# A change to a kernel

A Trainium2 kernel in raw Bass. Each change is traced through the code before it is run; then its result is given, and at the end why.

## The inputs

From the reference program:

~~~python
D_MODEL = 1024
BATCH = 1
SEQ = 512
DEPTH = 2
GRID_W = 64
CTX_LEN = 256
N_MIXERS = 3
N_MOD = 9
D_FF = 2816
EPS = 1e-6
N_FOURIER_GROUPS = 4
D_CONV = D_MODEL
CONV_K = 31
N_HEADS = 16
HEAD_DIM = D_MODEL // N_HEADS
WIN_R = 8
WIN_C = 16
Q_BLOCK_C = 16
K_BAND_C = 32
N_COL_BLOCKS = GRID_W // Q_BLOCK_C
NEG_INF = -1e30
N_LAYERS_A = len(range(0, DEPTH, N_MIXERS))
N_LAYERS_B = len(range(1, DEPTH, N_MIXERS))
N_LAYERS_C = len(range(2, DEPTH, N_MIXERS))
kernel_name = "hybrid_fnet_conformer_natten_prefix_dit"
_drawn_inputs = setup_inputs
def setup_inputs(seed: int = 0) -> dict:
    key = jax.random.key(seed)
    ks = jax.random.split(key, 24)
    D = D_MODEL
    def nrm(k, shape, s):
        return jax.random.normal(k, shape, jnp.float32) * s
    return {
        "x": nrm(ks[0], (BATCH, SEQ, D), 1.0),
        "c": nrm(ks[1], (BATCH, D), 1.0),
        "ctx": nrm(ks[2], (BATCH, CTX_LEN, D), 1.0),
        "c_ctx": nrm(ks[3], (D,), 1.0),
        "w_mod": nrm(ks[4], (DEPTH, D, N_MOD * D), 0.5 * D ** -0.5),
        "b_mod": nrm(ks[5], (DEPTH, N_MOD * D), 0.02),
        "w_ff_in": nrm(ks[6], (DEPTH, 2, D, 2 * D_FF), D ** -0.5),
        "w_ff_out": nrm(ks[7], (DEPTH, 2, D_FF, D), D_FF ** -0.5),
        "fnet_w_out": nrm(ks[8], (N_LAYERS_A, D, D), D ** -0.5),
        "fnet_b_out": nrm(ks[9], (N_LAYERS_A, D), 0.02),
        "conv_w_in": nrm(ks[10], (N_LAYERS_B, D, 2 * D_CONV), D ** -0.5),
        "conv_b_in": nrm(ks[11], (N_LAYERS_B, 2 * D_CONV), 0.02),
        "conv_w_dw": nrm(ks[12], (N_LAYERS_B, CONV_K, D_CONV), CONV_K ** -0.5),
        "conv_b_dw": nrm(ks[13], (N_LAYERS_B, D_CONV), 0.02),
        "conv_ln_g": 1.0 + nrm(ks[14], (N_LAYERS_B, D_CONV), 0.02),
        "conv_ln_b": nrm(ks[15], (N_LAYERS_B, D_CONV), 0.02),
        "conv_w_out": nrm(ks[16], (N_LAYERS_B, D_CONV, D), D_CONV ** -0.5),
        "conv_b_out": nrm(ks[17], (N_LAYERS_B, D), 0.02),
        "na_w_qkv": nrm(ks[18], (N_LAYERS_C, D, 3 * D), D ** -0.5),
        "na_q_gain": 1.0 + nrm(ks[19], (N_LAYERS_C, HEAD_DIM), 0.02),
        "na_k_gain": 1.0 + nrm(ks[20], (N_LAYERS_C, HEAD_DIM), 0.02),
        "na_rpb": nrm(ks[21], (N_LAYERS_C, N_HEADS, 2 * WIN_R - 1, 2 * WIN_C - 1), 0.1),
        "na_w_o": nrm(ks[22], (N_LAYERS_C, D, D), D ** -0.5),
    }
def setup_inputs(seed=0):
    import zlib
    import numpy as np
    out = dict(_drawn_inputs(seed))
    spreads = {}
    factors = {'fnet_b_out': 8.0,
     'conv_b_in': 8.0,
     'conv_b_dw': 8.0,
     'conv_ln_g': 8.0,
     'conv_ln_b': 8.0,
     'conv_b_out': 8.0}
    for name, (base, spread) in spreads.items():
        noise = np.random.default_rng([zlib.crc32(name.encode()), seed]).standard_normal(out[name].shape)
        drawn = base * np.exp(spread * noise) if base else spread * noise
        out[name] = __import__('jax').numpy.asarray(drawn.astype(out[name].dtype))
    for name, factor in factors.items():
        out[name] = (out[name] * factor).astype(out[name].dtype)
    return out
~~~

## The kernel

This version passes the check below. Parts that the changes do not touch are left out, as marked.

~~~python
from contextlib import ExitStack
import numpy as np
import concourse.bass as bass
from concourse import mybir
F32 = mybir.dt.float32
F32R = mybir.dt.float32r
ALU = mybir.AluOpType
ACT = mybir.ActivationFunctionType
P = 128
EPS = 1e-6
N_GROUPS = 4
def hybrid_backbone(nc, x, c, w_mod, b_mod, w_ff_in, w_ff_out, fnet_w_out, fnet_b_out, conv_w_in,
                    conv_b_in, conv_w_dw, conv_b_dw, conv_ln_g, conv_ln_b, conv_w_out, conv_b_out,
                    dft_pair, dft_tail, out):
    T = x.shape[1]
    D = x.shape[2]
    KD = D // P
    TC = T // P
    FF = w_ff_out.shape[2]
    NI = FF // (2 * P)
    TAPS = conv_w_dw.shape[1]
    HALO = TAPS // 2
    NV = 9
    MU = 512
    UC = MU // P
    NMU = NV * D // MU
    GW = D // N_GROUPS
    assert T == 512 and D == 1024 and FF == NI * 2 * P and NI % 2 == 1 and GW == 2 * P
    HEAD = 4
    ROWS = 2 * NMU
    HEAD_ROW = ROWS - HEAD
    FF_UNIT0 = [HEAD, HEAD + NI + 1, HEAD + 2 * (NI + 1), None]
    UNIT_STEPS = [NI - 1, NI - 1, 2 * NMU - FF_UNIT0[2] - 2]
    LOOP_STEPS = [4, 4, 2, 4]
    assert NI == 11 and UNIT_STEPS[2] == 6
# ... lines 36 to 39 left out
    POOL_TAPS = [list(range(e, e + p)) for e, p in SPLIT]
    DVE_TAPS = [list(range(e + p, TAPS)) for e, p in SPLIT]
    assert sum(e - NE for e, _ in SPLIT) <= 13
    def before(ch, taps, less=0):
# ... lines 44 to 46 left out
    FF_PHASE = [FFA, FFB, FFC, FFD]
# ... lines 48 to 55 left out
    for ph, f in ((FFA, 0), (FNET, None), (FFB, 1), (FFC, 2), (CONV, None), (FFD, 3)):
        nxt = ph + 1
        if f is not None:
# ... lines 59 to 74 left out
    PAIR = {FFA: 0, FNET: NI, FFB: NI + 3, FFC: 2 * NI + 3, CONV: 3 * NI + 3, FFD: 3 * NI + 9}
    TAIL = {FFA: 0, FNET: NI, FFB: NI + 1, FFC: 2 * NI + 1, FFD: 3 * NI + 1}
    HB = {"x": 0, FFA: KD}
# ... lines 78 to 84 left out
    NORM_PROJ = {2: FNET, 6: CONV}
    HALF_ADDS = KD - 2
    HT = T // 2
    HALF = [slice(0, HT), slice(HT, T)]
    def last_round_h(f):
        return HB[FF_PHASE[f]] + KD * (NI - 1)
    def h_ready(n, hf, o):
        if n in NORM_FF:
            return last_round_h(NORM_FF[n]) + KD * hf + o + 1
        first = HB[NORM_PROJ[n]]
        return first + o + 1 if o < KD - 2 else first + KD - 2 + 2 * hf + (o - KD + 2) + 1
    MOD_CALLS = [(0, 2, 0), (2, 4, HEAD), (4, NI + 3, HEAD + 2), (NI + 3, NI + 5, NI + 5),
                 (NI + 5, 2 * NI + 4, NI + 7), (2 * NI + 4, 2 * NMU - 2, 2 * NI + 6)]
    MOD_T_BANK = [0, 6, 0, 6, 0, 0]
    GATE_MOD = [3, 5, 6, 7]
# ... lines 100 to 102 left out
    OUT_ORDER = [(2 * hf + t, half) for hf in range(2) for half in range(2) for t in range(2)]
    OUT_BY_ACT = [0, 1, 2, 3, 5, 7]
    ctx = ExitStack()
    with ctx:
        def sb(name, shape, dt=F32):
            return ctx.enter_context(nc.sbuf_tensor(name, shape, dt))
        def sem(name):
            return ctx.enter_context(nc.semaphore(name))
        h = sb("h", [P, KD, T])
        a_hi = sb("a_hi", [P, KD, T], F32R)
        a_lo = sb("a_lo", [P, KD, T], F32R)
        p_hi = sb("p_hi", [P, 2, 2, T], F32R)
        p_lo = sb("p_lo", [P, 2, 2, T], F32R)
# ... lines 116 to 119 left out
        raw_mod = sb("raw_mod", [P, 2, 4, MU])
        mod_acc = sb("mod_acc", [P, MU])
        mod_acc_hi = sb("mod_acc_hi", [P, MU], F32R)
        mod_acc_lo = sb("mod_acc_lo", [P, MU], F32R)
        tmp_a = sb("tmp_a", [P, 2, T])
        tmp_b = sb("tmp_b", [P, 2, T])
        tmp_c = sb("tmp_c", [P, 2, T])
        sq_sum = sb("sq_sum", [P, T])
        u_pad = sb("u_pad", [P, 3, T + 2 * HALO])
# ... lines 129 to 139 left out
        silu_c = sb("silu_c", [P, KD])
# ... lines 141 to 145 left out
        table_dummy = sb("table_dummy", [P, 1])
        vec_rows = tmp_c[0:64, 1, 0:P]
        bmod_rows = tmp_c[0:NV * KD, 0, 0:2 * P].rearrange("k (l p) -> k l p", l=2)
        wdw_rows = raw_down[0:TAPS, 0:KD]
        y_conv = raw_mod[:].rearrange("p a b n -> p (a b) n")
        y_hi = p_hi[:].rearrange("p a b n -> p (a b) n")
        y_lo = p_lo[:].rearrange("p a b n -> p (a b) n")
        extra_taps = [tmp_b[:].rearrange("p a n -> p (a n)")[:, m * P:(m + 1) * P] for m in range(8)]
        extra_taps += [mod_acc[:, m * P:(m + 1) * P] for m in range(4)] + [tap_last[:]]
        pool_acc = tmp_c
        pool_term = raw_down[:].rearrange("p a n -> p (a n)").rearrange("p (s n) -> p s n", s=TERMS)
        diag = tmp_b[:, 0].rearrange("p (t n) -> p t n", t=TC)
        x_rows = raw_mod[:].rearrange("p a b n -> p (a b n)").rearrange("p (t d) -> p t d", t=TC)
        out_rows = [raw_pair[s][:].rearrange("p a b n -> p (a b n)").rearrange("p (t d) -> p t d", t=TC)
                    for s in range(2)]
        slot_rows = [raw_pair[s][:].rearrange("p a b n -> p (a b n)").rearrange("p (k n) -> p k n", k=KD)
                     for s in range(2)]
        head_rows = [slot_rows[1], slot_rows[1], slot_rows[0], raw_mod[:].rearrange("p a b n -> p (a b) n")]
        C_COL, B_IN, B_DW, LN_G, LN_B, B_OUT, B_FNET = 0, 8, 24, 32, 40, 48, 56
        ps = [ctx.enter_context(nc.psum_tensor(f"bank{b}", [P, 512], F32)) for b in range(8)]
        TOK_BANK, RSTD_BANK, MEAN_BANK, MOD_BANK, Y_SUM_BANK = 4, 5, 6, 7, 7
        HEAD_BANK = {2: 2, 3: 3}
        HALF_BANK = {1: (3, 5), 2: (4, 5), 3: (3, 5), 4: (3, 5), 6: (4, 5)}
        def tok_bank(n, hf):
            return ps[HALF_BANK[n][hf]][:, 0:2]
        def half_tmp(k):
# ... lines 172 to 177 stand in the diff
        s_x_in = sem("x_loaded")
        s_head_in = [sem(f"head_half_loaded{n}") for n in range(2 * HEAD)]
        s_pair_in = [sem(f"pair_loaded{s}") for s in range(2)]
        s_down_in = sem("down_loaded")
        s_mod_in = [sem(f"mod_half_loaded{n}") for n in range(2)]
        s_out = sem("out_stored")
        s_const = sem("constants_ready")
        s_c_t = sem("c_transposed")
        s_vec_t = sem("vec_transposed")
        s_vec = sem("vec_ready")
        s_silu_c = sem("silu_c_ready")
        s_take = sem("chunk_for_h_ready")
        s_h = sem("h_chunk_updated")
# ... lines 191 to 196 stand in the diff
        s_mod_split = sem("mod_split_ready")
        s_mod_sum = sem("mod_summed")
        s_mod_row = sem("mod_rows_updated")
        s_mod_t = sem("mod_transposed")
        s_mod = sem("mod_ready")
        s_gate = sem("gate_ready")
        s_gu = sem("gate_up_ready")
        s_silu = sem("silu_ready")
        s_prod = sem("product_ready")
        s_p_hi = sem("p_hi_ready")
        s_p = sem("p_ready")
        s_center = sem("centered_ready")
        s_sq = sem("square_ready")
        s_sq_sum = sem("squares_added")
        s_tok = sem("token_sums")
        s_std = sem("token_std")
        s_rstd = sem("token_rstd")
        s_diag = sem("diag_ready")
        s_rb = sem("rstd_broadcast")
        s_t = sem("normed_ready")
        s_a_hi = sem("a_hi_ready")
        s_a_full = sem("a_full_ready")
        s_a = sem("a_ready")
        s_half_sq = [sem(f"half_square_ready{hf}") for hf in range(2)]
        s_half_add = [sem(f"half_squares_added{hf}") for hf in range(2)]
# ... lines 222 to 263 left out
        def _(sp):
# ... lines 265 to 283 left out
            def mod_unit(layer, col):
                v = w_mod[layer].rearrange("(k p) n -> p k n", p=P)
                return [v[:, 4 * half:4 * half + 4, bass.ds(col, MU)] for half in range(2)]
            def mod_loads(unit, layer, col):
                for half, src in enumerate(mod_unit(layer, col)):
                    sp.wait_ge(s_mod_mac, unit * 8 - 24 + 4 * (half + 1))
                    sp.dma_start(raw_mod[:, half], src).then_inc(s_mod_in[half], 16)
            for t in range(TC):
                sp.dma_start(x_rows[:, t], x[0, t * P:(t + 1) * P, :]).then_inc(s_x_in, 16)
            def head_load(unit):
                for half, src in enumerate(mod_unit(0, unit * MU)):
                    sp.dma_start(head_rows[unit][:, 4 * half:4 * half + 4], src).then_inc(
                        s_head_in[2 * unit + half], 16)
# ... lines 297 to 300 left out
            sp.wait_ge(s_mod_mac, KD)
# ... lines 302 to 305 left out
            for half, src in enumerate(mod_unit(0, HEAD * MU)):
                sp.dma_start(raw_mod[:, half], src).then_inc(s_mod_in[half], 16)
            sp.wait_ge(s_mod_mac, 2 * KD)
# ... lines 309 to 311 left out
            def ff_step(f, i, unit, layer, col, load_up):
                if load_up is not None:
# ... lines 314 to 322 left out
                if unit is not None:
                    mod_loads(unit, layer, col)
            def feed_forward(f, next_pairs):
                first = PAIR[FF_PHASE[f]]
                u0 = FF_UNIT0[f]
                if u0 is not None:
                    layer, j0 = layer_unit(u0 + 1)
                    ff_step(f, 0, u0 + 1, layer, j0 * MU, lambda: ff_pair(f, 2, first + 2))
                    layer, j0 = layer_unit(u0 + 2)
                    mod_loads(u0 + 2, layer, j0 * MU)
                    layer, j0 = layer_unit(u0 + 3)
                else:
                    ff_step(f, 0, None, 0, 0, lambda: ff_pair(f, 2, first + 2))
                def step(i, odd, with_unit):
                    load_up = lambda: ff_pair(f, i + 2, first + 3 + odd)
                    if with_unit:
                        ff_step(f, i, i + (u0 + 2), layer, i * MU + (j0 - 1) * MU, load_up)
# ... lines 340 to 344 left out
                for i in range(1 + 2 * LOOP_STEPS[f], NI - 2):
                    step(i, (i - 1) % 2, i < UNIT_STEPS[f])
                for n, i in enumerate((NI - 2, NI - 1)):
                    load_up = next_pairs[n] if next_pairs else None
                    if f < 2:
                        unit = u0 + 2 + i
# ... lines 351 to 381 left out
            for n, (t, half) in enumerate(OUT_ORDER):
                sp.wait_ge(s_out_row, n + 1)
                sp.dma_start(out[0, t * P:(t + 1) * P, half * 512:(half + 1) * 512],
                             out_rows[0][:, t, half * 512:(half + 1) * 512]).then_inc(s_out, 16)
            sp.wait_ge(s_out, 16 * 2 * TC)
        @block.gpsimd
        def _(pool):
            pool.memset(ident[:], 0.0).then_inc(s_const, 1)
            pool.memset(ones[:], 1.0).then_inc(s_const, 1)
            pool.memset(mean_w[:], 1.0 / D).then_inc(s_const, 1)
            pool.memset(eps_col[:], EPS).then_inc(s_const, 1)
            pool.memset(u_pad[:], 0.0).then_inc(s_const, 1)
            pool.memset(ones_r[:].bitcast(F32), 1.0).then_inc(s_const, 1)
            pool.memset(mod_rows[:], 0.0).then_inc(s_const, 1)
            pool.wait_ge(s_const, 7)
            pool.affine_select(out=ident[:], in_=ident[:], compare_op=ALU.not_equal, fill=1.0, base=0,
                               pattern=[[-1, P]], channel_multiplier=1).then_inc(s_const, 1)
            def square_add(n, hf, o):
                hs, r = HALF[hf], HN.index(n)
                pool.wait_ge(s_half_sq[hf], KD * r + o + 1)
                if o == 1:
                    pool.tensor_tensor(sq_sum[:, hs], tmp_a[:, 0, hs], tmp_a[:, 1, hs],
                                       ALU.add).then_inc(s_half_add[hf], 1)
                else:
                    pool.wait_ge(s_half_add[hf], HALF_ADDS * r + o - 1)
                    pool.tensor_tensor(sq_sum[:, hs], sq_sum[:, hs], tmp_a[:, o % 2, hs],
                                       ALU.add).then_inc(s_half_add[hf], 1)
            def ff_square_adds(n):
                for hf in range(2):
                    for o in range(1, KD - 1):
                        square_add(n, hf, o)
            def project_square_adds(n):
                for o in range(1, KD - 2):
                    for hf in range(2):
# ... lines 416 to 424 stand in the diff
                acc = pool_acc[:, ch % 2]
                for j in range(len(POOL_TAPS[ch]) - 1):
                    term = before(ch, POOL_TAPS) + j + 1
                    pool.wait_ge(s_term, term + 1)
                    if j == 0:
                        if ch >= 2:
                            pool.wait_ge(s_tap, before(ch - 2, DVE_TAPS) + 2)
                        pool.tensor_tensor(acc, pool_term[:, (term - 1) % TERMS], pool_term[:, term % TERMS],
                                           ALU.add).then_inc(s_pool_tap, 1)
                    else:
                        pool.wait_ge(s_pool_tap, adds)
                        pool.tensor_tensor(acc, acc, pool_term[:, term % TERMS], ALU.add).then_inc(s_pool_tap, 1)
                    adds += 1
            project_square_adds(6)
        @block.scalar
        def _(act):
            def pair_hi(unit, pair, j):
                b = unit[0]
                act.wait_ge(s_pair_in[pair % 2], 32 * (pair // 2 + 1))
                act.activation(w_hi[b][:], raw_pair[pair % 2][:, :, j, :], ACT.Copy).then_inc(s_w_hi[b], 1)
            def down_hi(b, loads):
                act.wait_ge(s_down_in, loads)
                act.activation(w_hi[b][:], raw_down[:], ACT.Copy).then_inc(s_w_hi[b], 1)
            def mod_hi(unit, sum_before=False):
                act.wait_ge(s_mod_mac, unit * 8 + 8)
                if sum_before:
                    act.wait_ge(s_mod_sum, unit)
                act.activation(mod_acc_hi[:], mod_acc[:], ACT.Copy).then_inc(s_mod_hi, 1)
# ... lines 453 to 498 left out
            def ff_norm(n, layer, v, next_hi_unit, among=None):
# ... lines 500 to 512 left out
                if among is None:
# ... lines 514 to 550 left out
            def gated(f, i, ch, par):
                silu(f, i, ch)
                product_hi(f, i, ch, par)
# ... lines 554 to 556 left out
            def product_hi(f, i, ch, par):
                act.wait_ge(s_prod, i * 2 + (2 * NI * f + ch + 1))
                act.activation(p_hi[:, par, ch], tmp_b[:, ch], ACT.Copy).then_inc(s_p_hi, 1)
            def next_hi(f, i, ch, par):
                pair = PAIR[FF_PHASE[f]] + par + 1
                act.wait_ge(s_pair_in[pair % 2], (i - par) * 16 + 32 * (pair // 2 + 1))
                b = UP[f][ch][0]
                act.activation(w_hi[b][:], raw_pair[pair % 2][:, :, ch, :], ACT.Copy).then_inc(s_w_hi[b], 1)
            def ff_step(f, i, par, unit, last_step, next_unit):
# ... lines 566 to 569 left out
                if unit is not None and sum_first:
                    mod_hi(unit, sum_before=True)
                gated(f, i, 0, par)
                if last_step:
                    down_hi(DOWN_LAST[f][0], 16 * (TAIL[FF_PHASE[f]] + NI))
                else:
                    next_hi(f, i, 0, par)
                if unit is not None and not sum_first:
                    mod_hi(unit)
                gated(f, i, 1, par)
                if not last_step:
                    next_hi(f, i, 1, par)
                elif next_unit is not None:
                    pair_hi(next_unit[0], next_unit[1], 0)
            def feed_forward(f, next_unit):
                u0 = FF_UNIT0[f]
# ... lines 586 to 588 left out
                if u0 is not None:
                    mod_hi(u0 - 2)
# ... lines 591 to 593 left out
                if u0 is not None:
                    mod_hi(u0 - 1, sum_before=True)
                def step(i, par, with_unit):
                    ff_step(f, i, par, i + (u0 - 1) if with_unit else None, isinstance(i, int) and i == NI - 1,
# ... lines 598 to 602 left out
                for i in range(2 + 2 * LOOP_STEPS[f], NI):
                    step(i, i % 2, f < 3 and i <= UNIT_STEPS[f])
# ... lines 605 to 612 left out
            act.activation(silu_c[:], ps[MOD_BANK][:, C_COL:C_COL + KD], ACT.Silu).then_inc(s_silu_c, 1)
# ... lines 614 to 616 left out
            act.wait_ge(s_mod, 2)
# ... lines 618 to 661 left out
            for ch in range(KD):
# ... lines 663 to 669 left out
                for j, tap in enumerate(POOL_TAPS[ch]):
                    term = before(ch, POOL_TAPS) + j
                    if term >= TERMS:
                        old = term - TERMS
                        c0 = max(k for k in range(ch + 1) if before(k, POOL_TAPS) <= old)
                        act.wait_ge(s_pool_tap, before(c0, POOL_TAPS, 1) + max(old - before(c0, POOL_TAPS), 1))
                    act.activation(pool_term[:, term % TERMS], u_pad[:, ch % 3, tap:tap + T], ACT.Identity,
# ... lines 677 to 694 left out
            for n, (t, half) in enumerate(OUT_ORDER):
                if n in OUT_BY_ACT:
# ... lines 697 to 699 left out
                    act.activation(out_rows[0][:, t, half * 512:(half + 1) * 512],
                                   ps[n % 4][:], ACT.Copy).then_inc(s_out_row, 1)
        @block.vector
        def _(dve):
            def pair_lo(unit, pair, j):
                b, use = unit
                dve.wait_ge(s_w_hi[b], use + 1)
                dve.tensor_tensor(w_lo[b][:], raw_pair[pair % 2][:, :, j, :], w_hi[b][:].bitcast(F32),
                                  ALU.subtract).then_inc(s_w[b], 1)
            def down_lo(unit):
                b, use = unit
                dve.wait_ge(s_w_hi[b], use + 1)
                dve.tensor_tensor(w_lo[b][:], raw_down[:], w_hi[b][:].bitcast(F32),
                                  ALU.subtract).then_inc(s_w[b], 1)
            def mod_mac(unit, half_ready, rows):
                for k in range(KD):
                    if k % 4 == 0:
                        half_ready(k // 4)
                    if k == 0:
                        if isinstance(unit, int) and unit > 0:
                            dve.wait_ge(s_mod_split, unit)
                        dve.tensor_scalar(mod_acc[:], rows(k), silu_c[:, 0:1], None,
                                          ALU.mult).then_inc(s_mod_mac, 1)
                    else:
                        dve.wait_ge(s_mod_mac, unit * 8 + k)
                        dve.scalar_tensor_tensor(out=mod_acc[:], in0=rows(k), scalar=silu_c[:, k:k + 1],
                                                 in1=mod_acc[:], op0=ALU.mult,
                                                 op1=ALU.add).then_inc(s_mod_mac, 1)
            def mod_lo(unit):
# ... lines 729 to 740 stand in the diff
                    dve.wait_ge(s_mod_row, unit)
                dve.scalar_tensor_tensor(out=mod_rows[:], in0=ps[MOD_BANK][0:ROWS, :],
                                         scalar=ident[0:ROWS, bass.ds(unit, 1)], in1=mod_rows[:],
                                         op0=ALU.mult, op1=ALU.add).then_inc(s_mod_row, 1)
            def mod_columns(call):
                dve.wait_ge(s_mod_t, call + 1)
                row_range_columns(call, *MOD_CALLS[call])
                if call == 0:
                    row_range_columns(call, ROWS - 2, ROWS, 2)
            def row_range_columns(call, row0, row1, unit0):
                n = row1 - row0
                cols = [v[:].rearrange("p l n -> p (l n)")[:, unit0 * UC:(unit0 + n) * UC].rearrange(
# ... lines 753 to 760 stand in the diff
                q = n // 5
                dve.wait_ge(s_sq, KD * q + o + 1)
                if o == 1:
                    dve.tensor_tensor(sq_sum[:], tmp_a[:, 0], tmp_a[:, 1], ALU.add).then_inc(s_sq_sum, 1)
                else:
                    dve.wait_ge(s_sq_sum, ADDS * q + o - 1)
                    dve.tensor_tensor(sq_sum[:], sq_sum[:], tmp_a[:, o % 2], ALU.add).then_inc(s_sq_sum, 1)
            def token_rstd(n):
                q = n // 5
                dve.wait_ge(s_std, q + 1)
                dve.reciprocal(tok_rstd[:], tok_std[:]).then_inc(s_rstd, 1)
                dve.wait_ge(s_rstd, q + 1)
                for t in range(TC):
                    dve.tensor_scalar(diag[:, t], ident[:], tok_rstd[:, t:t + 1], None,
                                      ALU.mult).then_inc(s_diag, 1)
            def normed(n, src, after=()):
                q = n // 5
                def lo(k):
                    dve.wait_ge(s_a_full, KD * q + k + 1)
                    dve.tensor_tensor(a_lo[:, k], tmp_c[:, k % 2], a_hi[:, k].bitcast(F32),
                                      ALU.subtract).then_inc(s_a, 1)
                    for at, work in after:
                        if at == k:
                            work()
                dve.wait_ge(s_rb, q + 1)
                for k in range(KD):
                    if k >= 2:
                        dve.wait_ge(s_a_full, KD * q + k - 1)
                    dve.tensor_tensor(tmp_b[:, k % 2], src[:, k], ps[RSTD_BANK][:], ALU.mult).then_inc(s_t, 1)
# ... lines 790 to 792 left out
            def half_rstd(n, hf):
# ... lines 794 to 798 left out
                for t in range(2 * hf, 2 * hf + 2):
                    dve.tensor_scalar(diag[:, t], ident[:], tok_rstd[:, t:t + 1], None,
                                      ALU.mult).then_inc(s_half_diag[hf], 1)
            def half_normed(n, hf, k, layer, v):
                hs, r = HALF[hf], HN.index(n)
                if k == 0:
                    dve.wait_ge(s_half_rb[hf], r + 1)
                    dve.wait_ge(s_mod, NORM_MOD[r])
# ... lines 807 to 811 left out
                dve.scalar_tensor_tensor(out=half_tmp(k)[:, hs], in0=h[:, k, hs],
                                         scalar=mod[:, layer, (v + 1) * KD + k:(v + 1) * KD + k + 1],
                                         in1=sq_sum[:, hs] if copied else rstd_bank(n, hf), op0=ALU.mult, op1=ALU.mult).then_inc(s_half_t[hf], 1)
            def half_lo(n, hf, k, layer, v):
                hs = HALF[hf]
                dve.wait_ge(s_half_hi[hf], KD * HN.index(n) + k + 1)
                dve.scalar_tensor_tensor(out=a_lo[:, k, hs], in0=half_tmp(k)[:, hs],
                                         scalar=mod[:, layer, v * KD + k:v * KD + k + 1],
                                         in1=a_hi[:, k, hs].bitcast(F32), op0=ALU.add,
                                         op1=ALU.subtract).then_inc(s_half_a[hf], 1)
# ... lines 822 to 827 left out
            def ff_norm(n, layer, v, call, next_lo_unit, among=None):
# ... lines 829 to 844 left out
                if among is None:
# ... lines 846 to 859 left out
                among()
                half_chunks(n, 0, range(6, 8), layer, v)
                half_chunks(n, 1, range(6, 8), layer, v)
            def gated(f, i, ch, par):
                gate_product(f, i, ch)
                product_lo(f, i, ch, par)
            def gate_product(f, i, ch):
                dve.wait_ge(s_silu, i * 2 + (2 * NI * f + ch + 1))
                dve.tensor_tensor(tmp_b[:, ch], tmp_a[:, ch], ps[2 * ch + 1][:], ALU.mult).then_inc(s_prod, 1)
            def product_lo(f, i, ch, par):
                dve.wait_ge(s_p_hi, i * 2 + (2 * NI * f + ch + 1))
                dve.tensor_tensor(p_lo[:, par, ch], tmp_b[:, ch], p_hi[:, par, ch].bitcast(F32),
                                  ALU.subtract).then_inc(s_p, 1)
            def flush(f, done, d):
                dve.wait_ge(s_take, done * KD + (HB[FF_PHASE[f]] + d + 1))
                dve.scalar_tensor_tensor(out=h[:, d], in0=ps[4 + d % 4][:], scalar=half_gate[:, f, d:d + 1],
                                         in1=h[:, d], op0=ALU.mult, op1=ALU.add).then_inc(s_h, 1)
            def flush_half(f, hf, d):
                hs = HALF[hf]
                dve.wait_ge(s_take, last_round_h(f) + KD * hf + d + 1)
                dve.scalar_tensor_tensor(out=h[:, d, hs], in0=ps[4 + d % 4][:, hs], scalar=half_gate[:, f, d:d + 1],
                                         in1=h[:, d, hs], op0=ALU.mult, op1=ALU.add).then_inc(s_h, 1)
            def next_lo(f, i, ch, par):
                b, use = UP[f][ch]
                pair_lo((b, i + (use + 1)), PAIR[FF_PHASE[f]] + par + 1, ch)
            def ff_step(f, i, par, unit, last_step, next_unit, after_down):
# ... lines 886 to 902 stand in the diff
                for d in range(KD):
                    flush(f, i - 1, d)
                if not last_step:
                    next_lo(f, i, 1, par)
                elif next_unit is not None:
# ... lines 908 to 927 stand in the diff
                    if f < 2:
                        mod_columns(1 + 2 * f)
                    la, v = f // 2, 2 if f % 2 == 0 else 8
                    dve.wait_ge(s_mod, GATE_MOD[f])
                    dve.tensor_scalar(half_gate[:, f], mod[:, la, v * KD:(v + 1) * KD], 0.5, None,
                                      ALU.mult).then_inc(s_gate, 1)
                    dve.wait_ge(s_gate, f + 1)
                def step(i, par, with_unit, after_down=None):
                    ff_step(f, i, par, i + (u0 - 1) if with_unit else None, isinstance(i, int) and i == NI - 1,
                            next_unit, after_down)
                step(1, 1, f < 3, gate_columns)
                with dve.Fori(0, LOOP_STEPS[f]) as r:
                    for odd in range(2):
                        step(r * 2 + (2 + odd), odd, f < 3)
                for i in range(2 + 2 * LOOP_STEPS[f], NI):
                    step(i, i % 2, f < 3 and i <= UNIT_STEPS[f])
            def project(n, layer, v, after, first_lo_unit):
                ph = NORM_PROJ[n]
                def update(e):
                    o, hf = PROJ[e]
                    d, hs = WO_ORDER[o], slice(0, T) if hf is None else HALF[hf]
                    dve.wait_ge(s_take, HB[ph] + e + 1)
                    dve.scalar_tensor_tensor(out=h[:, d, hs], in0=ps[o % 4][:, hs],
                                             scalar=mod[:, layer, 5 * KD + d:5 * KD + d + 1], in1=h[:, d, hs],
                                             op0=ALU.mult, op1=ALU.add).then_inc(s_h, 1)
                for o in range(KD - 2):
# ... lines 954 to 973 left out
            def add_mixer_bias(layer, col):
                dve.wait_ge(s_mod, (4, 7)[layer])
                dve.tensor_tensor(mix_bias[:, layer], mod[:, layer, 5 * KD:6 * KD], vecs[:, col:col + KD],
                                  ALU.mult).then_inc(s_bias, 1)
                dve.wait_ge(s_bias, (KD + 1) * layer + 1)
                for d in range(KD):
                    dve.tensor_scalar(h[:, d], h[:, d], mix_bias[:, layer, d:d + 1], None,
                                      ALU.add).then_inc(s_bias, 1)
# ... lines 982 to 988 left out
            def head_mac(unit):
                def ready(half):
                    dve.wait_ge(s_head_in[2 * unit + half], 16)
                mod_mac(unit, ready, lambda k: head_rows[unit][:, k])
            def head_row(unit):
# ... lines 994 to 998 left out
                dve.scalar_tensor_tensor(out=mod_rows[:], in0=ps[HEAD_BANK[unit]][0:ROWS, :],
                                         scalar=ident[0:ROWS, HEAD_ROW + unit:HEAD_ROW + unit + 1],
                                         in1=mod_rows[:], op0=ALU.mult, op1=ALU.add).then_inc(s_head_row, 1)
# ... lines 1002 to 1004 left out
            mod_lo(0)
# ... lines 1006 to 1009 left out
            mod_lo(1)
# ... lines 1011 to 1018 left out
            for v in range(NV):
                dve.tensor_scalar(bmv[:, :, v], bm[:, :, v], 1.0 if v % 3 == 1 else 0.0, None,
                                  ALU.add).then_inc(s_vec, 1)
# ... lines 1022 to 1028 left out
            def spectrum_lo(g):
                for t in range(TC):
                    dve.wait_ge(s_y_hi, TC * g + t + 1)
                    dve.tensor_tensor(y_lo[:, t], ps[t][:], y_hi[:, t].bitcast(F32), ALU.subtract).then_inc(s_y, 1)
# ... lines 1033 to 1035 left out
            for g in range(N_GROUPS):
                if g + 1 < N_GROUPS:
                    spectrum_lo(g + 1)
                for cc in range(2):
                    dve.wait_ge(s_f_hi, 2 * g + cc + 1)
                    dve.tensor_tensor(a_lo[:, 2 * g + cc], ps[SEQ_BANKS[g][cc]][:], a_hi[:, 2 * g + cc].bitcast(F32),
                                      ALU.subtract).then_inc(s_f, 1)
# ... lines 1043 to 1055 left out
            for ch in range(KD + 1):
                if ch < KD:
# ... lines 1058 to 1060 left out
                    dve.scalar_tensor_tensor(out=u_pad[:, ch % 3, HALO:HALO + T], in0=ps[2 * (ch % 2)][:],
                                             scalar=vecs[:, B_IN + ch:B_IN + ch + 1], in1=tmp_a[:, ch % 2],
                                             op0=ALU.add, op1=ALU.mult).then_inc(s_u, 1)
# ... lines 1064 to 1073 left out
                for j, tap in enumerate(DVE_TAPS[c1]):
                    src, w = u_pad[:, c1 % 3, tap:tap + T], wdw[:, c1, tap:tap + 1]
                    if j == 0 and apart:
                        dve.tensor_scalar(even, src, w, None, ALU.mult).then_inc(s_tap, 1)
# ... lines 1078 to 1088 left out
                    dve.scalar_tensor_tensor(out=dst, in0=src, scalar=w, in1=acc, op0=ALU.mult,
                                             op1=ALU.add).then_inc(s_tap, 1)
                dve.wait_ge(s_tap, taps + n_taps)
                if apart:
                    dve.tensor_tensor(y_conv[:, c1], y_conv[:, c1], even, ALU.add).then_inc(s_merge, 1)
                    dve.wait_ge(s_merge, c1 + 1)
                    dve.wait_ge(s_pe_tap, c1 + 1)
                dve.tensor_tensor(y_conv[:, c1], y_conv[:, c1], bank, ALU.add).then_inc(s_merge, 1)
                if c1 >= 1:
# ... lines 1098 to 1100 left out
                    dve.tensor_tensor(sq_sum[:] if apart else ps[Y_SUM_BANK][:],
                                      y_conv[:, 0] if c1 == 1 else ps[Y_SUM_BANK][:], y_conv[:, c1],
                                      ALU.add).then_inc(s_y_sum, 1)
# ... lines 1104 to 1106 left out
            for d in range(KD):
                dve.tensor_tensor(y_conv[:, d], y_conv[:, d], ps[MEAN_BANK][:],
                                  ALU.subtract).then_inc(s_center, 1)
# ... lines 1110 to 1122 left out
            for n, (t, half) in enumerate(OUT_ORDER):
                if n not in OUT_BY_ACT:
                    dve.wait_ge(s_out_t, n + 1)
                    dve.wait_ge(s_out_row, n)
                    dve.tensor_copy(out_rows[0][:, t, half * 512:(half + 1) * 512],
                                    ps[n % 4][:]).then_inc(s_out_row, 1)
        @block.tensor
        def _(pe):
# ... lines 1131 to 1134 left out
            def mod_sum(unit):
                pe.wait_ge(s_mod_split, unit + 1)
                pe.matmul(ps[MOD_BANK][0:ROWS, :], ones_r[:], mod_acc_hi[:], start=True, stop=False,
                          skip_group_check=True)
                pe.matmul(ps[MOD_BANK][0:ROWS, :], ones_r[:], mod_acc_lo[:], start=False, stop=True,
                          skip_group_check=True).then_inc(s_mod_sum, 1)
# ... lines 1141 to 1147 left out
            def head_sum(unit):
                for half in range(2):
                    pe.wait_ge(s_head_in[2 * unit + half], 16)
                    for k in range(4 * half, 4 * half + 4):
                        ins = pe.matmul(ps[HEAD_BANK[unit]][0:ROWS, :], silu_c[:, k:k + 1].to_broadcast([P, ROWS]),
# ... lines 1153 to 1205 left out
            def first_two(units, n, done):
                for hf in range(2):
                    for ch, (b, use) in enumerate(units):
                        if hf == 0:
                            pe.wait_ge(s_w[b], use + 1)
                        ins = in_half(b, 2 * ch, n, hf, ch == 0)
                        if hf == 1:
                            ins.then_inc(done, 1)
            def in_chunk(b, banks, waits_a, done):
                for k in range(KD):
                    if waits_a:
                        pe.wait_ge(s_a_hi, k + 1)
                    for s in range(2):
                        tile_hi, tile_lo = w_hi[b][:, s * KD + k], w_lo[b][:, s * KD + k]
                        pe.matmul(ps[banks + s][:], tile_hi, a_hi[:, k], start=k == 0, stop=False,
                                  skip_group_check=True)
                        pe.matmul(ps[banks + s][:], tile_lo, a_hi[:, k], start=False, stop=False,
                                  skip_group_check=True)
                    if waits_a:
                        pe.wait_ge(s_a, k + 1)
                    for s in range(2):
                        ins = pe.matmul(ps[banks + s][:], w_hi[b][:, s * KD + k], a_lo[:, k], start=False,
                                        stop=k == KD - 1, skip_group_check=True)
                ins.then_inc(done, 1)
            def up(f, i, ch, waits_a):
                b, use = UP[f][ch]
                pe.wait_ge(s_w[b], i + (use + 1))
                if not (isinstance(i, int) and i == 0):
                    pe.wait_ge(s_prod, i * 2 + (2 * NI * f + ch - 1))
                in_chunk(b, 2 * ch, waits_a, s_gu)
            def down(f, done, par, unit):
                b = DOWN[f][0]
                pe.wait_ge(s_w[b], done + (DOWN[f][1] + 1))
                pe.wait_ge(s_p, done * 2 + (2 * NI * f + 2))
                for d in range(KD):
                    if d >= 4:
                        pe.wait_ge(s_h, done * KD + (HB[FF_PHASE[f]] + d - 3))
                    else:
                        pe.wait_ge(s_h, done * KD + (HB[FF_PHASE[f]] + d - 3))
                    if d == 3 and unit is not None:
                        pe.wait_ge(s_mod_row, unit + 1)
                    for j in range(2):
                        ins = product(ps[4 + d % 4][:], w_hi[b][:, j * KD + d], w_lo[b][:, j * KD + d],
                                      p_hi[:, par, j], p_lo[:, par, j], j == 0, j == 1)
                    ins.then_inc(s_take, 1)
            def feed_forward(f, n):
                u0 = FF_UNIT0[f]
                if f == 0:
                    up(f, 0, 0, True)
                    up(f, 0, 1, False)
                else:
                    first_two(UP[f], n, s_gu)
                if u0 is not None:
                    pe.wait_ge(s_mod_row, u0 - 2)
                    mod_sum(u0 - 2)
                def step(i, par, with_unit, late_unit=False):
                    up(f, i, 0, False)
                    if late_unit:
                        pe.wait_ge(s_mod_row, u0 - 1)
                        mod_sum(u0 - 1)
                        if f < 2:
                            mod_transpose(1 + 2 * f)
                    up(f, i, 1, False)
                    unit = None
                    if with_unit:
                        unit = i + (u0 - 1)
                        if late_unit:
                            pe.wait_ge(s_mod_row, u0)
                        else:
                            pe.wait_ge(s_h, i * KD + (HB[FF_PHASE[f]] - KD))
                        mod_sum(unit)
                    down(f, i - 1, 1 - par, unit)
                step(1, 1, f < 3, late_unit=f < 3)
                with pe.Fori(0, LOOP_STEPS[f]) as r:
                    for odd in range(2):
                        step(r * 2 + (2 + odd), odd, f < 3)
                for i in range(2 + 2 * LOOP_STEPS[f], NI):
                    step(i, i % 2, f < 3 and i <= UNIT_STEPS[f])
                b, use = DOWN_LAST[f]
                pe.wait_ge(s_w[b], use + 1)
                pe.wait_ge(s_p, 2 * NI * (f + 1))
            def last_down(f, hf, ds):
                hs, b = HALF[hf], DOWN_LAST[f][0]
                for d in ds:
                    pe.wait_ge(s_h, last_round_h(f) + KD * hf + d - 3)
                    for j in range(2):
                        ins = product(ps[4 + d % 4][:, hs], w_hi[b][:, j * KD + d], w_lo[b][:, j * KD + d],
                                      p_hi[:, 0, j, hs], p_lo[:, 0, j, hs], j == 0, j == 1)
                    ins.then_inc(s_take, 1)
            def last_round(f, n):
                last_down(f, 0, range(4))
                mod_transpose(2 if f == 0 else 3 + f)
                last_down(f, 0, range(4, KD))
                last_down(f, 1, range(4))
                half_sums(n, 0)
                last_down(f, 1, range(4, 6))
                half_spread(n, 0)
                last_down(f, 1, range(6, KD))
            def project(uses, order_waits, n):
                first = HB[NORM_PROJ[n]]
                for e, (o, hf) in enumerate(PROJ):
                    b, use = uses[o // 2]
                    hs, dd = slice(0, T) if hf is None else HALF[hf], o % 2
                    if dd == 0 and hf != 1:
                        pe.wait_ge(s_w[b], use + 1)
                    if o >= 4:
                        pe.wait_ge(s_h, first + (o - 3 if hf != 1 else e - 1))
# ... lines 1313 to 1401 left out
            def conv_taps(ch):
# ... lines 1403 to 1406 left out
                for j, tap in enumerate(PE_TAPS[ch]):
                    pe.wait_ge(s_diag_tap, before(ch, PE_TAPS) + j + 1)
                    ins = pe.matmul(ps[4 + ch % 2][:], tap_matrix(ch, j), u_pad[:, ch % 3, tap:tap + T],
# ... lines 1410 to 1428 left out
            def out_transpose(n):
                t, half = OUT_ORDER[n]
                pe.wait_ge(s_h, last_round_h(3) + KD * (n // 4) + 4 * half + 4)
                if n >= 4:
                    pe.wait_ge(s_out_row, n - 3)
                for j in range(4):
                    ins = pe.transpose(ps[n % 4][:, j * P:(j + 1) * P], h[:, 4 * half + j, t * P:(t + 1) * P], ident[:])
# ... lines 1436 to 1443 left out
def dft_tables(T, D):
# ... lines 1445 to 1448 left out
    ks = np.arange(T)
    ang = 2 * np.pi * ((ks[:, None] * ks[None, :]) % T) / T
    seq = np.concatenate([np.cos(ang), -np.sin(ang)], axis=1) / np.sqrt(T)
    unit0 = np.zeros((P, 16, P))
    unit0[:, :8] = chan.reshape(2, P, 4, P).transpose(1, 0, 2, 3).reshape(P, 8, P)
    rows = seq.reshape(T // P, P, 2 * T).transpose(1, 0, 2)
# ... lines 1455 to 1478 left out
~~~

## The check

Each version is built for the chip and then run in the instruction-level simulator with its race detector on. The run must end, and the outputs must be finite and agree with the reference within bounds. A version can fail by a data race, a semaphore race, a deadlock, NaN or inf, wrong values, a read of memory that it has not written, or a refusal by the build. The simulator fills memory that was never written with NaN and refuses most reads of bytes that still belong to an earlier tile.

## Change 1, to the kernel above

~~~diff
--- before.py
+++ after.py
@@ -172,6 +172,7 @@
             return (tmp_b if k % 4 < 2 else tmp_c)[:, k % 2]
         def rstd_bank(n, hf):
             return ps[HALF_BANK[n][hf]][:, HT:T]
+        mod_term = u_pad[:, 0:2, HALO:HALO + T]
         SEQ_BANKS = [(4, 6)] * (N_GROUPS - 1) + [(1, 2)]
         s_c_in = sem("c_loaded")
         s_vec_in = sem("vec_loaded")
@@ -191,6 +192,7 @@
         s_w_hi = [sem(f"w_hi_ready{b}") for b in range(3)]
         s_w = [sem(f"w_ready{b}") for b in range(3)]
         s_mod_mac = sem("mod_accumulated")
+        s_mod_term = sem("mod_term_ready")
         s_head_sum = sem("head_summed")
         s_head_row = sem("head_rows_updated")
         s_mod_hi = sem("mod_hi_ready")
@@ -416,9 +418,40 @@
                         square_add(n, hf, o)
                 for hf in range(2):
                     square_add(n, hf, KD - 2)
+            def mod_unit(unit):
+                loads = unit * 16 + 16 * (3 - HEAD)
+                def term(j):
+                    if j % 4 == 0:
+                        pool.wait_ge(s_mod_in[j // 4], loads)
+                    if j >= 3:
+                        pool.wait_ge(s_mod_mac, unit * 8 + j - 1)
+                    pool.tensor_scalar(mod_term[:, j % 2], raw_mod[:, j // 4, j % 4], silu_c[:, j:j + 1], None,
+                                       ALU.mult).then_inc(s_mod_term, 1)
+                pool.wait_ge(s_mod_in[0], loads)
+                pool.wait_ge(s_mod_split, unit)
+                pool.tensor_scalar(mod_acc[:], raw_mod[:, 0, 0], silu_c[:, 0:1], None,
+                                   ALU.mult).then_inc(s_mod_mac, 1)
+                term(1)
+                for j in range(1, KD):
+                    if j + 1 < KD:
+                        term(j + 1)
+                    pool.wait_ge(s_mod_term, unit * 7 + j - 14)
+                    pool.wait_ge(s_mod_mac, unit * 8 + j)
+                    pool.tensor_tensor(mod_acc[:], mod_acc[:], mod_term[:, j % 2], ALU.add).then_inc(s_mod_mac, 1)
+                pool.wait_ge(s_mod_hi, unit + 1)
+                pool.wait_ge(s_mod_sum, unit)
+                pool.tensor_tensor(mod_acc_lo[:], mod_acc[:], mod_acc_hi[:].bitcast(F32),
+                                   ALU.subtract).then_inc(s_mod_split, 1)
+            def ff_units(f):
+                first = FF_UNIT0[f] - 2
+                for unit in range(first, first + UNIT_STEPS[f] + 2):
+                    mod_unit(unit)
+            ff_units(0)
             ff_square_adds(1)
             project_square_adds(2)
+            ff_units(1)
             ff_square_adds(3)
+            ff_units(2)
             ff_square_adds(4)
             adds = 0
             for ch in range(KD):
@@ -729,12 +762,6 @@
                 dve.wait_ge(s_mod_hi, unit + 1)
                 dve.tensor_tensor(mod_acc_lo[:], mod_acc[:], mod_acc_hi[:].bitcast(F32),
                                   ALU.subtract).then_inc(s_mod_split, 1)
-            def mod_half_ready(loads):
-                def ready(half):
-                    dve.wait_ge(s_mod_in[half], loads)
-                return ready
-            def ring_rows(k):
-                return raw_mod[:, k // 4, k % 4]
             def mod_row(unit):
                 dve.wait_ge(s_mod_sum, unit + 1)
                 if not isinstance(unit, int) or unit > 0:
@@ -753,8 +780,6 @@
                     "p (u c) -> p c u", c=UC) for v in (mod, bmod)]
                 src = ps[MOD_T_BANK[call]][:, 0:UC * ROWS].rearrange("p (c u) -> p c u", c=UC)[:, :, row0:row1]
                 dve.tensor_tensor(cols[0], src, cols[1], ALU.add).then_inc(s_mod, 1)
-            def ring_mac(unit):
-                mod_mac(unit - 2, mod_half_ready(16 * (unit - HEAD + 1)), ring_rows)
             def square_add(n, o):
                 if o == 0:
                     return
@@ -886,17 +911,11 @@
                 down_lo((DOWN[f][0], i + (DOWN[f][1] - 1)))
                 if after_down is not None:
                     after_down()
-                if unit is not None:
-                    mod_mac(unit, mod_half_ready(i * 16 + 16 * (FF_UNIT0[f] - HEAD + 2)), ring_rows)
-                if unit is not None and after_down is not None:
-                    mod_lo(unit)
                 gated(f, i, 0, par)
                 if last_step:
                     down_lo(DOWN_LAST[f])
                 else:
                     next_lo(f, i, 0, par)
-                if unit is not None and after_down is None:
-                    mod_lo(unit)
                 gated(f, i, 1, par)
                 if unit is not None:
                     mod_row(unit)
@@ -908,20 +927,13 @@
                     pair_lo(next_unit[0], next_unit[1], 0)
             def feed_forward(f, next_unit):
                 u0 = FF_UNIT0[f]
-                if u0 is not None:
-                    ring_mac(u0)
                 gate_product(f, 0, 0)
                 next_lo(f, 0, 0, 0)
-                if u0 is not None:
-                    mod_lo(u0 - 2)
                 product_lo(f, 0, 0, 0)
-                if u0 is not None:
-                    mod_mac(u0 - 1, mod_half_ready(16 * (u0 + 2 - HEAD)), ring_rows)
                 gated(f, 0, 1, 0)
                 next_lo(f, 0, 1, 0)
                 if u0 is not None:
                     mod_row(u0 - 2)
-                    mod_lo(u0 - 1)
                 def gate_columns():
                     if u0 is not None:
                         mod_row(u0 - 1)
~~~

### Trace

1. The diff in order.
 - `mod_term = u_pad[:, 0:2, HALO:HALO + T]`: a new name over the interior of u_pad slots 0 and 1, each [P,512].
 - `s_mod_term`: one more semaphore.
 - Pool block: `mod_unit` and `ff_units`, with calls before `ff_square_adds(1)`, `ff_square_adds(3)` and `ff_square_adds(4)`. They touch raw_mod, silu_c, mod_acc, mod_acc_hi, mod_acc_lo, s_mod_in, s_mod_mac, s_mod_split, s_mod_hi and s_mod_sum.
 - Vector block: `mod_half_ready`, `ring_rows` and `ring_mac` go, as do the `mod_mac` and `mod_lo` calls in `ff_step` and `feed_forward`. `mod_row` stays.

2. Unit ranges. HEAD = 4, NI = 11, so FF_UNIT0 = 4, 16, 28 and UNIT_STEPS = 10, 10, 6. `ff_units` gives 2..13, 14..25 and 26..33. The other engines use u0-2, u0-1 and i+u0-1 for i = 1..UNIT_STEPS: 2, 3, 4..13 for f=0, and 26, 27, 28..33 for f=2. The ranges agree, with units 0 and 1 left to `mod_lo(0)` and `mod_lo(1)` on Vector.

3. Load counts. `loads = unit * 16 + 16 * (3 - HEAD)` is 16*(unit-1): 16, 32 and 48 for units 2, 3 and 4, and 208 for unit 14. The removed lines gave 16*(4-4+1) = 16, 16*(4+2-4) = 32, 16+16*2 = 48 and 16*(16-4+1) = 208. They are equal.

4. Can two loads on one s_mod_in half be in flight, so that a wait passes early? SP issues the load for unit 5 half 0 after s_mod_mac reaches 5*8-24+4 = 20. That needs the multiply and adds 1 to 3 of modulation unit 2, all after Pool waited for 16 on that half. Half 1 waits for 24, after `term(4)` waited on it. One load per half is in flight.

5. Is raw_mod overwritten while a term reads it? Value 20 is posted by add 3, which waited `s_mod_term >= 2*7+3-14 = 3`, so terms 1, 2 and 3 had read rows 1 to 3. Row 0 was read by the multiply that made 17. At 24, add 7 waited for term 7. Closed on the first unit; for unit 33 the final term wait is 231+7-14 = 224, exactly 32 units of 7.

6. The two term slots. `term(j)` for j >= 3 waits `unit * 8 + j - 1`; add j-2 raises the count to unit*8+j-1, and that add read slot j%2. Terms 1 and 2 carry no wait: the slots' former readers are adds 7 and 6 of the previous unit. Pool passed `s_mod_hi >= unit` there, which ACT posts only after s_mod_mac reached that unit's eighth count. Reuse is ordered.

7. Pool after Pool. The Trainium skill's GPSIMD page says successive Pool instructions do not synchronise the cores, and that a core owns 16 partitions. All operands here stay in their own partitions, and each add also waits on the term and the previous add. `term(j+1)` issued before the wait for term j is on the same in-order engine, so its increment comes after.

8. mod_acc. The next unit's first multiply waits `s_mod_split >= unit`; the subtract that posts it follows `s_mod_hi`, so both readers, ACT's copy and Pool's subtract, are finished. Unit 2 waits for 2, posted by Vector's `mod_lo(1)`. That also separates Vector's s_mod_mac and s_mod_split increments from Pool's, so no wait is met by the wrong engine. It also carries order for silu_c, whose reader on Vector preceded it.

9. mod_acc_lo is read by PE in `mod_sum(unit-1)`; Pool waits `s_mod_sum >= unit`. Closed.

10. mod_acc_hi is the delicate one. ACT's plain `mod_hi(unit)` has no s_mod_sum wait. Formerly Vector's multiply of that unit came after `mod_row(unit-1)`, which waited for the sum. Pool's multiply waits for its load and the split, so that order is lost. What else orders it? ACT calls it after `gated(f, i, 0, par)`, and product_hi waits s_prod for `up(f,i,0)`'s product. That product needs the finished gate and up banks, and PE issued `mod_sum(unit-1)` in step i-1 ahead of `up(f,i,0)`. The Trainium skill's TensorE page states that MATMULs complete in program order. So the sum's read is over. The lines defining the silu wait and `sum_first` are left out. In step 1 PE's `mod_sum(u0-1)` follows `up(f,1,0)`, so there ACT needs the `sum_before=True` branch; the removed Vector code placed `mod_lo` before `gated` exactly in that step, which fits `sum_first` for i = 1. The start-up `mod_hi(u0-1, sum_before=True)` waits itself.

11. Bank 7. Could an earlier split let PE overwrite it before Vector reads? In a steady step PE waits s_h for all flushes through round i-2, and the previous `down` waited `s_mod_row` at d = 3. In step 1 it waits `s_mod_row >= u0-1`, then `u0`. At the phase start PE waits `s_mod_row >= u0-2` right before `mod_sum(u0-2)`, which for f = 1 and 2 also follows `first_two`, whose inputs depend on Vector's norm of the flushed h. Ordered without the Vector split.

12. Other order lost with the removed Vector waits. For f = 3, u0 is None, and `feed_forward` and `ff_step` on Vector already ran without any of these calls. Weight, tmp_b and p_lo reuse hang on s_w_hi, s_p_hi and s_take, which remain. For f < 3, `mod_row` still waits s_mod_sum.

13. Deadlock. In a step the chain is SP load, Pool multiply, ACT copy after gate 0, Pool subtract, PE sum, Vector `mod_row`, PE `down`. Pool's only backward waits are the previous sum and split. Pool's norm adds 1, 2, 3 and 4 belong after FFA, FNET, FFB and FFC, matching the calls. In step 1, ACT's copy of unit u0 waits for `mod_sum(u0-1)`, which needs Vector's `mod_row(u0-2)`, already issued in round 0. No cycle appears.

14. u_pad. Pool's memset is followed by the s_const wait, and mod_term writes columns HALO to HALO+T only, so the zero halos survive. Vector rewrites that interior per channel in the convolution, after `mod_row(33)`, which follows Pool's last access through split and sum. The same chain covers y_conv over raw_mod and extra_taps over mod_acc. No printed earlier use of u_pad exists.

15. Legality and values. Pool touches SBUF only; the [P,1] scalar matches the Vector form. A product then an add replaces the one instruction, the same multiply and add in the same order.

16. Forecast: a pass. The riskiest access is ACT's overwrite of mod_acc_hi; it is closed by `gated(f, i, 0, par)` standing before `mod_hi(unit)`, with the step-1 branch the residual doubt because its definition is left out.

Verdict before the run: it passes the check (chance of passing: 85 in 100).

### Result

The version failed with a data race.

~~~text
PsumBankConflict: PSUM bank conflict (core 0): PE WRITE(bank6) and the earlier DVE READ(bank6) both use PSUM bank 6, partitions 0-31, and nothing orders them: the earlier instruction is DVE instruction #83 and engine PE is only synchronized with DVE instructions through #82.
Prior Instruction I-4055 : DVE TensorTensor wait:S[mod_transposed]>=2 out=[dt.float32@mod_set+16:[[144, 128], [1, 4], [4, 2]]] in=[dt.float32@bank6_set+2:[[512, 128], [36, 4], [1, 2]], dt.float32@bmod_set+16:[[144, 128], [1, 4], [4, 2]]] op=AluOpType.add  update:S[mod_ready]++1
Current Instruction I-6398 :  PE Matmult wait:S[h_chunk_updated]>=7 out=[dt.float32@bank6_set:[[512, 128], [1, 512]]] in=[dt.float32r@p_hi_set:[[2048, 128], [1, 512]], dt.float32r@w_hi2_set+256:[[2048, 128], [1, 128]]] start_tensor_calc=True stop_tensor_calc=False tile_size=(128, 128) tile_position=(0, 0) 
~~~

## Trying a fix

PE writes bank 6 while Vector's #83, `mod_columns(1)`, may still read it; PE is synchronized only through #82. The write is `down(0, 0, ...)` at d = 2: its wait is 8 + 2 - 3 = 7 on s_h, a count from before the phase. In step 1 `mod_transpose(1)` fills bank 6 and PE then waits only for `mod_row(3)`, which precedes `mod_columns(1)`. Formerly `mod_sum(4)` waited for s_mod_split 5, posted by Vector's `mod_lo(4)` behind `after_down()`. Removing that `mod_lo` call and splitting on Pool lost the order. PE must wait for the column add itself: s_mod reaches GATE_MOD[f], 3 for f = 0 and 5 for f = 1, where call 3 uses bank 6 alike. Waiting in the step-1 branch covers both and leaves Pool's work intact.

~~~diff
--- before.py
+++ after.py
@@ -1284,4 +1284,6 @@
                         if late_unit:
                             pe.wait_ge(s_mod_row, u0)
+                            if f < 2:
+                                pe.wait_ge(s_mod, GATE_MOD[f])
                         else:
                             pe.wait_ge(s_h, i * KD + (HB[FF_PHASE[f]] - KD))
~~~

The new wait puts every bank 6 write of step 1's `down` after Vector's read, for both phases that transpose there. Call 0 posts two s_mod counts and each later call one, so 3 and 5 are exact. No cycle appears: `mod_columns` needs only the transpose that PE issued earlier, and PE formerly waited for a later Vector instruction. The remaining risk is another order that the Vector split carried, hidden by this first failure, perhaps in left-out lines. Chance of passing: 83 in 100.

The patched version passed the check.

The pass confirms that PE lacked an order after Vector's bank 6 read. The patch cures this for calls 1 and 3, though no run tested call 3's wait alone; the patched version was not run on a chip. It also holds back `mod_sum(unit)` and `down`'s d = 0 and 1, which do not touch bank 6, as the order before the change did. "PE then waits only for `mod_row(3)`" is false: s_w, s_p and Pool's s_mod_split are waited for too, none covering the read.

## Why change 1 failed

The rule is that a wait orders only what the posting engine had finished when it posted, with whatever that engine had itself waited for. Before the change, Vector's place in its own program order, with `after_down()` ahead of `mod_lo(unit)`, protected the bank; in step 1 Pool's split waits for that step's `mod_columns` neither directly nor through another engine. The Trainium skill's PSUM page says a TensorE write meeting a VectorE read in one bank and quadrant raises `PSUM_COLLISION` and colliding readers mostly get wrong data, so on a chip Vector's read could come back wrong if the two overlap (not run).

The trace in hindsight. No step visited bank 6. Step 11 asked only "Bank 7. Could an earlier split let PE overwrite it before Vector reads?", and step 12 named weight, tmp_b and p_lo reuse and `mod_row`'s wait, leaving out `mod_columns`. Neither asked what else the split had covered for PE.

The printed code showed it: `MOD_T_BANK` gives bank 6, `down` writes `ps[4 + d % 4]`, and `gate_columns` calls `mod_row(u0 - 1)` before `mod_columns(1 + 2 * f)`. Step 11 even quoted the wait for `u0`, which ends one Vector instruction too early.

The counts in steps 3 to 6 hold on recount. The residual doubt in steps 10 and 16, the overwrite of mod_acc_hi, is not what failed; the patched version leaves it unchanged and passes. Step 16's forecast of a pass was false, and its riskiest access was the wrong one.

To carry over. When a semaphore's producer moves to another engine, list every earlier instruction of the old producer that its waiters relied on, those on each PSUM bank the waiter writes next included, and check that another order still covers each; where none does, add a wait.
